# A change to a kernel

A Trainium2 kernel in Tile. Each change is traced through the code before it is run; then its result is given, and at the end why.

## The inputs

From the reference program:

~~~python
D_MODEL = 2048
BATCH = 1
SEQ = 128
DEPTH = 1
DEC_BATCH = 1
DEC_SEQ = 128
PAST_LEN = 128
GRID_W = 64
EPS = 1e-6
D_FF = 4 * D_MODEL
HG_HEADS = 8
HG_DK = 128
HG_DV = 128
HG_F = HG_HEADS * HG_DK
HG_V = HG_HEADS * HG_DV
HG_CHUNK = 16
CM_GROUPS = 8
CM_GROUP_DIM = 128
CM_W = CM_GROUPS * CM_GROUP_DIM
CM_CHUNK = 128
GDN_HEADS = 8
GDN_DK = 128
GDN_DV = 128
GDN_K = GDN_HEADS * GDN_DK
GDN_V = GDN_HEADS * GDN_DV
GDN_QKV = 2 * GDN_K + GDN_V
GDN_CHUNK = 64
CONV_K = 3
IN_SIZES = (HG_F, HG_V, HG_V, HG_F, HG_F,
            CM_W, CM_W,
            GDN_QKV, GDN_V, 2 * GDN_HEADS, 2 * GDN_HEADS,
            3 * D_MODEL)
IN_DIM = sum(IN_SIZES)
kernel_name = 'hybrid_hgrn2_gmlp_gdn_diffusion_step'
_first_inputs = setup_inputs
_narrow_inputs = setup_inputs
~~~

The reference program's inputs, by name, type and shape:

~~~text
x_prompt: float32 [1, 128, 2048]
x_sample: float32 [1, 128, 2048]
c: float32 [1, 2048]
state_hgrn: float32 [1, 1, 2, 8, 128, 128]
state_gdn: float32 [1, 1, 2, 8, 128, 128]
c_ctx: float32 [2048]
norm1_g: float32 [1, 2048]
norm2_g: float32 [1, 2048]
w_mod: float32 [1, 2048, 12288]
b_mod: float32 [1, 12288]
w_in: float32 [1, 2048, 17440]
hg_lb: float32 [1, 2, 1024]
hg_onorm_g: float32 [1, 128]
cm_vnorm_g: float32 [1, 1024]
cm_ws: float32 [1, 8, 128, 128]
cm_bs: float32 [1, 8, 128]
gdn_conv: float32 [1, 3, 3, 3072]
gdn_A_log: float32 [1, 2, 8]
gdn_dt_bias: float32 [1, 2, 8]
gdn_onorm_g: float32 [1, 128]
w_br_hg: float32 [1, 1024, 2048]
w_br_cm: float32 [1, 1024, 2048]
w_br_gdn: float32 [1, 1024, 2048]
w_out: float32 [1, 2048, 2048]
w_ff1: float32 [1, 2048, 8192]
w_ff2: float32 [1, 8192, 2048]
final_g: float32 [2048]
~~~

## The kernel

This version passes the check below. Parts that the changes do not touch are left out, as marked.

~~~python
from contextlib import ExitStack
import numpy as np
import concourse.bass as bass
import concourse.tile as tile
from concourse import mybir
F32 = mybir.dt.float32
F32R = mybir.dt.float32r
U8 = mybir.dt.uint8
AF = mybir.ActivationFunctionType
ALU = mybir.AluOpType
AX = mybir.AxisListType
P = 128
D = 2048
KT = D // P
NB = 1024
EPS = 1e-6
LOOK = 2
MARGIN = 0.6
SLACK = 0.5
TABLES = (AF.Silu, AF.Sigmoid, AF.Gelu, AF.Exp, AF.Sqrt)
HEADS = 8
W = "wait"
def _ap(t, off, dims, parts=None):
    p0 = list(t.ap[0])
    if parts is not None:
        p0[1] = parts
    return bass.AP(t.tensor, t.offset + off, [p0] + [list(d) for d in dims])
class Meter:
    def __init__(self, eng, book, key):
        self.eng, self.book, self.key, self.table = eng, book, key, None
# ... lines 31 to 57 left out
    def __init__(self, nc, book):
        self.tensor, self.scalar_m = Meter(nc.tensor, book, "pe"), Meter(nc.scalar, book, "act")
        self.vector, self.sync, self.gpsimd = Meter(nc.vector, book, "dve"), nc.sync, nc.gpsimd
        self.scalar = self.scalar_m
        self.scalar_dma = nc.scalar
class Backbone:
    def __init__(self, ctx, tc, I, O, dbg=None, stop=None):
        self.t = dict(pe=0.0, dve=0.0, act=0.0)
        self.tc, self.nc, self.I, self.O = tc, Engines(tc.nc, self.t), I, O
        self.dbg_fn, self.stop = dbg, stop
        e = ctx.enter_context
        self.cp = e(tc.tile_pool(name="cp", bufs=1))
        self.sp = e(tc.tile_pool(name="sp", bufs=1))
        self.rawp = e(tc.tile_pool(name="rawp", bufs=3))
        self.hlp = e(tc.tile_pool(name="hlp", bufs=LOOK + 1))
        self.tp = e(tc.tile_pool(name="tp", bufs=1))
        self.sm = e(tc.tile_pool(name="sm", bufs=2))
        self.psb = e(tc.tile_pool(name="psb", bufs=6, space=bass.MemoryType.PSUM))
        self.psf = e(tc.tile_pool(name="psf", bufs=1, space=bass.MemoryType.PSUM))
        self.drp = e(tc.tile_pool(name="drp", bufs=1, space=bass.MemoryType.DRAM))
        self.n = 0
        self.fillers, self.wake, self.kids = [], {}, set()
        self.background = None
# ... lines 81 to 83 left out
    def nm(self, s):
        self.n += 1
        return f"{s}_{self.n}"
    def slot(self, z, shape, dt=F32):
        n = int(np.prod(shape[1:]))
        t = self.sp.tile([P, 2080 if z in (8, 9, 10) else 2048], dt, tag=f"z{z}", name=self.nm(f"z{z}"))
        v = t[:, :n]
        if len(shape) == 3:
            v = v.rearrange("p (a b) -> p a b", a=shape[1])
        elif len(shape) == 4:
            v = v.rearrange("p (a b c) -> p a b c", a=shape[1], b=shape[2])
        return v
    def mid(self, z, shape, dt=F32):
        n = int(np.prod(shape[1:]))
        t = self.sp.tile([P, 1024], dt, tag=f"m{z}", name=self.nm(f"m{z}"))
        v = t[:, :n]
        if len(shape) == 3:
            v = v.rearrange("p (a b) -> p a b", a=shape[1])
        elif len(shape) == 4:
            v = v.rearrange("p (a b c) -> p a b c", a=shape[1], b=shape[2])
        return v
    def take(self):
        i = self.free_tmps.pop(0)
        return i, self.tp.tile([P, 512], F32, tag=f"tp{i}", name=self.nm("tp"))
    def gettmp(self):
        while not self.free_tmps:
            yield W
        return self.take()
    def puttmp(self, i):
        self.free_tmps.append(i)
    def small(self, n, tag):
        return self.sm.tile([P, n], F32, tag=tag, name=self.nm(tag))
    def getbank(self):
        while not self.free_banks:
            yield W
        i = self.free_banks.pop(0)
        return i, self.psf.tile([P, 512], F32, tag=f"f{i}", name=self.nm("pf"))
    def putbank(self, i):
        self.free_banks.append(i)
    def grab(self):
        while not self.free_banks:
            self.t["pe"] += 0.1
            for g in list(self.fillers):
                self.step(g)
        i = self.free_banks.pop(0)
        return i, self.psf.tile([P, 512], F32, tag=f"f{i}", name=self.nm("pf"))
    def dbg(self, name, ap):
        if self.dbg_fn is not None:
            self.dbg_fn(self, name, ap)
    def add(self, gen, first=False):
        n = len(self.fillers)
        if self.background in self.fillers:
            n = self.fillers.index(self.background)
        self.fillers.insert(0 if first else n, gen)
        return gen
    def pump(self, margin=MARGIN):
        t = self.t
        busy = lambda: max(t["dve"], t["act"]) >= t["pe"] + margin
        go = True
        while go and not busy():
            go = False
            for g in list(self.fillers):
                if busy():
                    break
                go |= self.step(g)
        self.fillers = [g for g in self.fillers if g not in self.dead]
    def step(self, g):
        t = self.t
        wake = self.wake.get(g, 0.0)
        if g in self.dead or wake > t["pe"] + 1e-6:
            return False
        was = dict(t)
        try:
            r = next(g)
        except StopIteration:
            self.dead.add(g)
            return False
        for k in t:
            if t[k] > was[k] and was[k] < wake:
                t[k] += wake - was[k]
        if r is not W and r >= 0:
            return True
        used = [t[k] for k in t if t[k] > was[k]]
        late = 0.0 if r is W else -r
        self.wake[g] = max([wake] + used) + (late if late or t["pe"] > was["pe"] or not used else SLACK)
        return self.wake[g] <= t["pe"] and bool(used)
    def finish(self, *gens):
        t, idle = self.t, 0
        while not all(g in self.dead for g in gens):
            was = dict(t)
            for g in list(self.fillers if idle > 3 else gens):
                while self.step(g):
                    pass
            if t == was:
                idle += 1
                t["pe"] += 0.3
            else:
                idle = 0
            for g in self.fillers:
                if g not in gens and any(g is c for c in self.kids):
                    while self.step(g):
                        pass
        self.fillers = [g for g in self.fillers if g not in self.dead]
    def together(self, *gens):
        for g in gens:
            self.kids.add(self.add(g, first=True))
        while not all(g in self.dead for g in gens):
            yield W
    def now(self, gen):
        while True:
            try:
                next(gen)
            except StopIteration as e:
                return e.value
    def drain(self, gen):
        self.finish(gen)
    def rsqrt(self, v, n, tag, scale=None):
# ... lines 201 to 208 left out
        nc.vector.scalar_tensor_tensor(out=r, in0=t, scalar=1.5, in1=r, op0=ALU.add, op1=ALU.mult)
        if scale is not None:
            nc.vector.tensor_scalar(out=r, in0=r, scalar1=scale, scalar2=None, op0=ALU.mult)
        return r
    def split(self, hi, lo, x):
        self.nc.scalar.copy(hi, x)
        self.nc.vector.tensor_tensor(out=lo, in0=x, in1=hi.bitcast(F32), op=ALU.subtract)
    def run_stream(self, steps):
# ... lines 217 to 223 left out
        def issue():
            while raws and st["dma"] < len(units):
                n = st["dma"]
                z = raws.pop(0)
                u = units[n]
                if z is None:
                    w = self.rawp.tile([P, NB], F32, tag="raw", name=self.nm("raw"))[:, :u.shape[1]]
                else:
                    w = self.slot(z, [P, NB])
                nc.sync.dma_start(w, u)
                self.tdma = max(self.tdma, t["dve"]) + 1.456e-3 * NB * u.shape[1] / 1024
                raw.append((w, self.tdma + 2, z))
                st["dma"] += 1
        def front():
            n = st["front"]
            s = steps[n]
            st["front"] += 1
            if "unit" not in s:
                return
            w, at, z = raw.pop(0)
# ... lines 244 to 246 left out
            if p is None:
                hi = self.hlp.tile([P, NB], F32R, tag="wh", name=self.nm("wh"))[:, :c]
                lo = self.hlp.tile([P, NB], F32R, tag="wl", name=self.nm("wl"))[:, :c]
# ... lines 250 to 253 left out
            hl[n] = (hi, lo, p, max(t["dve"], t["act"]))
            if z is None or st["dma"] < self.lend - 8:
                raws.append(z)
            issue()
        issue()
        before = 0.0
        for i, s in enumerate(steps):
            t["dve"], t["act"] = max(t["dve"], before), max(t["act"], before)
            while st["front"] < len(steps) and pairs:
                if st["front"] > i and raw and raw[0][1] > max(t["pe"], before) + 1.5:
                    break
                front()
            if s["kind"] == "mm":
# ... lines 267 to 270 left out
                self.pump()
                if p is None or st["dma"] < self.lend:
                    pairs.append(p)
            elif s["kind"] == "call":
                s["do"]()
    def block(self, units, nk, xh, xl, evac, orient="B", pre=None):
        nc = self.nc
        st = {}
        steps = []
        per = nk // len(units)
        nb = 4 // per
        def do(u, hi, lo):
            if u == 0:
                if pre is not None:
                    pre()
                st["b"] = [self.psb.tile([P, 512], F32, tag="b", name=self.nm("pb")) for _ in range(nb)]
            for k in range(u * per, u * per + per):
                off = (k - u * per) * (NB // per)
                ah, al = xh(k), xl(k)
                for c in range(2 * nb if orient == "B" else nb):
                    if orient == "B":
                        o = st["b"][c // 2][:, (c % 2) * 256:(c % 2) * 256 + 256]
                        w = slice(off + c * P, off + c * P + P)
                        ops = ((hi[:, w], ah), (lo[:, w], ah), (hi[:, w], al))
                        first, lastc = c % 2 == 0, c % 2 == 1
                    else:
                        o = st["b"][c]
                        w = slice((c % 2) * 512, (c % 2) * 512 + 512)
                        t = slice((c // 2) * P, (c // 2) * P + P)
                        ops = ((ah[:, t], hi[:, w]), (ah[:, t], lo[:, w]), (al[:, t], hi[:, w]))
                        first = lastc = True
                    for j, (a, b) in enumerate(ops):
                        nc.tensor.matmul(o, lhsT=a, rhs=b, start=(k == 0 and j == 0 and first),
                                         stop=(k == nk - 1 and j == 2 and lastc), skip_group_check=True)
                    if lastc:
                        self.pump()
            if u == len(units) - 1:
                t = self.t
                t["act"], t["dve"] = max(t["act"], t["pe"] - 2), max(t["dve"], t["pe"] - 2)
                evac(st["b"])
        for u in range(len(units)):
            steps.append(dict(kind="mm", unit=units[u], do=lambda hi, lo, u=u: do(u, hi, lo)))
        return steps
    def setup(self):
        nc, I = self.nc, self.I
        c = lambda name, shape, dt=F32: self.cp.tile(shape, dt, tag=name, name=name)
        self.xin = [self.slot(10, [P, 8, 256]), self.slot(11, [P, 8, 256])]
        cv = self.small(32, "cv")
        nc.sync.dma_start(cv, I["cvec"])
        for i in range(2):
            nc.sync.dma_start(self.xin[i], I["xT"][:, 8 * i:8 * i + 8, :])
        self.modc = c("modc", [P, 6, 16, 2])
        self.gs = c("gs", [P, 2, 16, 2])
        self.sel = c("sel", [4, 2])
        nc.scalar_dma.dma_start(self.sel, I["sel"])
        self.cs = c("cs", [P, 16, 2])
        nc.scalar.activation(self.cs.rearrange("p k v -> p (k v)"), cv, AF.Silu)
        self.cst = c("cst", [P, 16, 4], F32R)
        self.split(self.cst[:, :, 0:2], self.cst[:, :, 2:4], self.cs)
        self.par = c("par", [P, 402])
        nc.scalar_dma.dma_start(self.par, I["par"])
        self.ident = c("ident", [P, P])
        nc.scalar_dma.dma_start(self.ident, I["ident"])
        self.tri = c("tri", [P, 4, P])
        nc.scalar_dma.dma_start(self.tri, I["tri"])
        self.hmask = c("hmask", [P, 7, P], U8)
        self.hm = self.mid(2, [P, 7, P])
        nc.scalar_dma.dma_start(self.hm, I["hmask"])
        self.rows = c("rows", [P, 32])
        nc.scalar_dma.dma_start(self.rows, I["rows"].partition_broadcast(P))
        par = self.par
        self.bmod = par[:, 0:96].rearrange("p (c n) -> p c n", c=6)
        self.n1g, self.n2g, self.fing = par[:, 96:112], par[:, 112:128], par[:, 128:144]
        self.hlb = par[:, 144:160]
        self.hgn, self.gdnn = par[:, 160:161], par[:, 161:162]
        self.vng = par[:, 162:170]
        self.conv = par[:, 170:386].rearrange("p (n w) -> p n w", n=24)
        self.ones = c("ones", [P, P])
        nc.vector.memset(self.ones, 1.0)
        self.lb = c("lb", [P, 16])
        self.oml = c("oml", [P, 16])
    def sumsq(self, bank, x, n0, n, late=True):
        nc = self.nc
        for j in range(0, n, 2):
            i, t = yield from self.gettmp()
            nc.scalar.activation(t.rearrange("p (a b) -> p a b", a=2), x[:, j:j + 2, :], AF.Square)
            if late:
                yield W
            for h in range(2):
                k = n0 + j + h
                nc.tensor.matmul(bank[:, :256], lhsT=self.ones, rhs=t[:, 256 * h:256 * h + 256], start=(k == 0), stop=(k == 15))
            self.puttmp(i)
    def rstd(self, bank):
        nc = self.nc
        vtr = self.mid(3, [P, 3, 256])
        v, t, r = (vtr[:, j, :] for j in range(3))
        nc.vector.tensor_scalar(out=v, in0=bank[:, :256], scalar1=1.0 / D, scalar2=EPS, op0=ALU.mult, op1=ALU.add)
        yield W
        nc.scalar.activation(t, v, AF.Sqrt)
        yield W
        nc.vector.reciprocal(r, t)
        nc.vector.scalar_tensor_tensor(out=t, in0=r, scalar=-0.5, in1=r, op0=ALU.mult, op1=ALU.mult)
        nc.vector.tensor_tensor(out=t, in0=t, in1=v, op=ALU.mult)
        nc.vector.scalar_tensor_tensor(out=r, in0=t, scalar=1.5, in1=r, op0=ALU.add, op1=ALU.mult)
        return r
# ... lines 376 to 397 left out
    def newH(self):
        self.Hh = self.sp.tile([P, 16, 256], F32R, tag="Hh", name=self.nm("Hh"))
        self.Hl = self.sp.tile([P, 16, 256], F32R, tag="Hl", name=self.nm("Hl"))
    def make_gs(self, which, n0, n):
        nc = self.nc
        g = (self.n1g, self.n2g)[which]
        sc = self.modc[:, 1 if which == 0 else 4, n0:n0 + n, :]
        nc.vector.scalar_tensor_tensor(out=self.gs[:, which, n0:n0 + n, :], in0=sc, scalar=1.0,
                                       in1=g[:, n0:n0 + n].unsqueeze(2).broadcast_to([P, n, 2]),
                                       op0=ALU.add, op1=ALU.mult)
    def start_steps(self, first, second):
        nc = self.nc
        st = {}
        self.chains = {}
        def norm():
            i, b = yield from self.getbank()
            for j in range(2):
                yield from self.sumsq(b, self.xin[j], 8 * j, 8)
            yield W
            st["r"] = yield from self.rstd(b)
            self.putbank(i)
            self.newH()
            nc.vector.tensor_copy(self.hmask, self.hm)
            yield W
            mx, ex = self.small(16, "l0"), self.small(16, "l1")
            nc.vector.tensor_reduce(out=mx, in_=self.hlb.unsqueeze(2), axis=AX.X, op=ALU.max)
            nc.vector.tensor_tensor(out=ex, in0=self.hlb, in1=mx, op=ALU.subtract)
            yield W
            nc.scalar.activation(ex, ex, AF.Exp)
            yield W
            nc.vector.reciprocal(mx, ex)
            nc.vector.tensor_tensor(out=ex, in0=ex, in1=mx, op=ALU.mult)
            nc.vector.tensor_tensor(out=self.lb, in0=ex, in1=ex, op=ALU.subtract)
            nc.vector.tensor_scalar(out=self.oml, in0=self.lb, scalar1=-1.0, scalar2=1.0, op0=ALU.mult, op1=ALU.add)
        def do(db, u, hi, lo):
            if u == 0:
                if db >= 2:
                    self.finish(self.chains[db - 2])
                st[db] = self.grab()
            if (db, u) == (0, 0):
                self.add(norm())
            o = st[db][1]
            for j in range(2):
                k = 2 * u + j
                w = slice(512 * j, 512 * j + 512)
                nc.tensor.matmul(o[:4], lhsT=self.cst[:, k, :], rhs=hi[:, w], start=(k == 0), stop=False, skip_group_check=True)
                nc.tensor.matmul(o[:2], lhsT=self.cst[:, k, 0:2], rhs=lo[:, w], start=False, stop=(k == 15), skip_group_check=True)
            if u == 7:
                self.chains[db] = self.add(chain(db), first=True)
        def chain(db):
            i, b = st[db]
            row = self.mid(db % 2, [P, 512])
            nc.scalar.copy(row[:4], b[:4])
            yield W
            for t in range(4):
                nc.tensor.matmul(b[:, 2 * t:2 * t + 2], lhsT=row[:4, t * P:t * P + P], rhs=self.sel, start=True, stop=True)
            yield W
            n0 = 2 * db
            nc.vector.tensor_tensor(out=self.modc[:, 0:2, n0:n0 + 2, :],
                                    in0=b[:, 0:8].rearrange("p (c a b) -> p c a b", c=2, a=2),
                                    in1=self.bmod[:, 0:2, n0:n0 + 2].unsqueeze(3).broadcast_to([P, 2, 2, 2]), op=ALU.add)
            self.putbank(i)
            self.make_gs(0, n0, 2)
            while "r" not in st:
                yield W
            yield from self.modulate(0, n0, self.xin[n0 // 8][:, n0 % 8:n0 % 8 + 2, :], st["r"])
        steps = []
        mods = [[dict(kind="mm", unit=self.I["wmods"][db, u], do=lambda hi, lo, db=db, u=u: do(db, u, hi, lo))
                 for u in range(8)] for db in range(8)]
        wins = []
        for db in range(8):
            wins.append([dict(kind="call", do=lambda db=db: self.finish(self.chains[db])), first[2 * db]])
            wins += [[first[2 * db + 1]], [second[db]]]
        at = {8 * (g // 3 + 1) + (5, 7, 10)[g % 3]: w for g, w in enumerate(wins)}
        allm = sum(mods, [])
        for n in range(80):
            steps += allm[n:n + 1]
# ... lines 475 to 477 left out
    def mods(self, chs):
        nc = self.nc
        todo = [(ch, qt, u) for ch in chs for qt in range(4) for u in range(16)]
        raw = {}
        def issue(n):
            if n < len(todo):
                ch, qt, u = todo[n]
                raw[n] = self.rawp.tile([P, 512], F32, tag="mraw", name=self.nm("mraw"))
                nc.sync.dma_start(raw[n], self.I["wmodr"][ch - 2, qt, u])
        issue(0)
        issue(1)
        yield W
        yield W
        for n, (ch, qt, u) in enumerate(todo):
            yield W
            issue(n + 2)
            if u == 0:
                acc = self.sp.tile([P, 2, 512], F32, tag="acc", name=self.nm("acc"))
            w = raw.pop(n)
            for v in range(2):
                c = self.cs[:, u, v:v + 1]
                if u == 0:
                    nc.vector.tensor_scalar(out=acc[:, v, :], in0=w, scalar1=c, scalar2=None, op0=ALU.mult)
                else:
                    nc.vector.scalar_tensor_tensor(out=acc[:, v, :], in0=w, scalar=c, in1=acc[:, v, :],
                                                   op0=ALU.mult, op1=ALU.add)
            if u < 15:
                continue
            yield -5.0
            i, b = yield from self.getbank()
            for m in range(4):
                for v in range(2):
                    nc.tensor.matmul(b[:, 2 * m + v:2 * m + v + 1], lhsT=acc[:, v, m * P:m * P + P],
                                     rhs=self.ones[:, 0:1], start=True, stop=True)
            yield W
            nc.vector.tensor_tensor(out=self.modc[:, ch, 4 * qt:4 * qt + 4, :],
                                    in0=b[:, 0:8].rearrange("p (a b) -> p a b", a=4),
                                    in1=self.bmod[:, ch, 4 * qt:4 * qt + 4].unsqueeze(2).broadcast_to([P, 4, 2]),
                                    op=ALU.add)
            self.putbank(i)
            self.moddone.add((ch, qt))
    def head_rms(self, x4):
        nc = self.nc
# ... lines 521 to 537 left out
    def norm_gate(self, otm, gate, gcol, hi, lo):
        nc = self.nc
        yield from self.head_rms(otm)
        def part(j):
            yield W
            k, t = yield from self.gettmp()
            i, b = yield from self.getbank()
            for hh in range(2):
                for s in range(2):
                    nc.tensor.transpose(b[:, hh * 256 + s * P:hh * 256 + s * P + P], otm[:, s, 2 * j + hh, :], self.ident)
            yield W
            t = t.rearrange("p (a b) -> p a b", a=2)
            nc.vector.scalar_tensor_tensor(out=t, in0=b.rearrange("p (a b) -> p a b", a=2), scalar=gcol,
                                           in1=gate[:, 2 * j:2 * j + 2, 0:256], op0=ALU.mult, op1=ALU.mult)
            self.putbank(i)
            yield W
            nc.scalar.copy(hi[:, 2 * j:2 * j + 2, :], t)
            yield W
            nc.vector.tensor_tensor(out=lo[:, 2 * j:2 * j + 2, :], in0=t, in1=hi[:, 2 * j:2 * j + 2, :].bitcast(F32), op=ALU.subtract)
            self.puttmp(k)
        yield from self.together(*(part(j) for j in range(4)))
    def hgrn_quarter(self, qd, buf):
# ... lines 560 to 562 left out
        KS = self.mid(2 + buf, [P, 2, 512])
        KM, ST = KS[:, 0, :], KS[:, 1, :]
# ... lines 565 to 586 left out
        m = 1
        while True:
            nb = 256 // m
            nc.scalar.copy(KM, _ap(Wt, 0, [[2 * m, nb], [1536 + m, 2], [1, m]]))
# ... lines 591 to 642 left out
        for hh in range(2):
            h = 2 * qd + hh
            for s in range(2):
                sh = slice((2 * hh + s) * P, (2 * hh + s) * P + P)
                nc.tensor.matmul(b[:, sh], lhsT=ST[:, sh], rhs=self.VA[:, s, h * P:h * P + P], start=True, stop=(s == 0))
                if s == 1:
                    nc.tensor.matmul(b[:, sh], lhsT=Wt[:, 2, sh], rhs=S0[:, 0, hh, :], start=False, stop=False)
                    nc.tensor.matmul(b[:, sh], lhsT=Wt[:, 1, sh], rhs=S0[:, 1, hh, :], start=False, stop=True)
        yield W
        nc.scalar.copy(self.otA[:, :, 2 * qd:2 * qd + 2, :].rearrange("p s h d -> p h s d"),
# ... lines 653 to 655 left out
    def hgrn_pair(self, buf):
        for qd in (buf, buf + 2):
            yield from self.hgrn_quarter(qd, buf)
        self.hg_done[buf] = True
    def hgrn_out(self):
        while not all(self.hg_done):
            yield W
        self.oah, self.oal = self.slot(5, [P, 8, 256], F32R), self.slot(6, [P, 8, 256], F32R)
        yield from self.norm_gate(self.otA, self.gA, self.hgn, self.oah, self.oal)
        self.dbg("oa", self.gA)
    def qkv_evac(self, part):
        nc = self.nc
        def pre():
            self.qkv[part] = self.slot(8 + part, [P, 8, 260])
            for c in (0, 129, 194, 259):
                nc.gpsimd.memset(self.qkv[part][:, :, c:c + 1], 0.0)
        def evac(b):
            x = self.qkv[part]
            for j in range(4):
                v = b[j].rearrange("p (h t) -> p h t", h=2)
                nc.scalar.copy(x[:, 2 * j:2 * j + 2, 1:129], v[:, :, 0:128])
                nc.scalar.copy(_ap(x, 2 * j * 260 + 130, [[260, 2], [65, 2], [1, 64]]),
                               _ap(b[j], 128, [[256, 2], [64, 2], [1, 64]]))
            self.gdn_ready[part] = True
        return pre, evac
    def conv_all(self):
        nc = self.nc
        prev = None
        def first(part, h):
            y = self.sm.tile([P, 260], F32, tag="cy", name=self.nm("cy"))
            nc.scalar.activation(y[:, 1:259], self.qkv[part][:, h, 1:259], AF.Copy, scale=self.conv[:, part * 8 + h, 4:5])
            return y
        def taps(part, h, y):
            w, xh = self.conv[:, part * 8 + h, :], self.qkv[part][:, h, :]
            for j, o in ((3, 0), (5, 2)):
                nc.vector.scalar_tensor_tensor(out=y[:, 1:259], in0=xh[:, o:o + 258], scalar=w[:, j:j + 1],
                                               in1=y[:, 1:259], op0=ALU.mult, op1=ALU.add)
            for dst, src, i in ((130, 195, 2), (195, 130, 0)):
                for j in range(3):
                    nc.vector.scalar_tensor_tensor(out=y[:, dst:dst + 64], in0=xh[:, src + j - 1:src + j + 63],
                                                   scalar=w[:, 3 * i + j:3 * i + j + 1], in1=y[:, dst:dst + 64],
                                                   op0=ALU.mult, op1=ALU.add)
        def last(part, h, y):
            xh = self.qkv[part][:, h, :]
            nc.scalar.activation(xh[:, 0:128], y[:, 1:129], AF.Silu)
            nc.scalar.activation(xh[:, 128:256].rearrange("p (r c) -> p r c", r=2), _ap(y, 130, [[65, 2], [1, 64]]), AF.Silu)
        for part in range(3):
            while not self.gdn_ready[part]:
                yield W
            yield W
# ... lines 706 to 717 left out
    def heads_all(self):
        nc = self.nc
        for part in range(2):
            while not self.conv_done[part]:
                yield W
            x = self.qkv[part]
# ... lines 724 to 739 left out
            rT = self.sm.tile([P, P], F32, tag="rT", name=self.nm("rT"), bufs=1)
            nc.scalar.copy(rT[:16], b[:16, 128:256])
            self.putbank(i)
            for j in range(4):
# ... lines 744 to 751 left out
                self.putbank(i)
        while not self.conv_done[2]:
            yield W
        x = self.qkv[2]
# ... lines 756 to 765 left out
    def ab_step(self):
        nc = self.nc
        st = {}
        def do(k, hi, lo):
            if k == 0:
                st["b"] = self.psb.tile([P, 512], F32, tag="b", name=self.nm("pb"))
            for kk in range(8 * k, 8 * k + 8):
                w = slice((kk % 8) * 32, (kk % 8) * 32 + 32)
                o = st["b"][:32, 0:256]
                nc.tensor.matmul(o, lhsT=hi[:, w], rhs=self.Hh[:, kk, :], start=(kk == 0), stop=False)
                nc.tensor.matmul(o, lhsT=lo[:, w], rhs=self.Hh[:, kk, :], start=False, stop=False)
                nc.tensor.matmul(o, lhsT=hi[:, w], rhs=self.Hl[:, kk, :], start=False, stop=(kk == 15))
            if k == 1:
                self.abT = self.sm.tile([P, 256], F32, tag="abT", name=self.nm("abT"), bufs=1)
                nc.scalar.copy(self.abT[:32], st["b"][:32, 0:256])
                self.ab_ready = True
        return [dict(kind="mm", unit=self.I["wab"][k], do=lambda hi, lo, k=k: do(k, hi, lo), budget=0.4) for k in range(2)]
    def gdn_gates(self):
        nc = self.nc
        while not self.ab_ready:
            yield W
        one = lambda name, shape: self.cp.tile(shape, F32, tag=name, name=name)
# ... lines 788 to 843 left out
    def gdn_first(self, s, hp, zb):
# ... lines 845 to 847 left out
        GT = z[:, 0:512].rearrange("p (d h t) -> p d h t", d=2, h=2)
        E = z[:, 512:1024].rearrange("p (d h t) -> p d h t", d=2, h=2)
        AA = z[:, 1024:2048].rearrange("p (x d h t) -> p x d h t", x=2, d=2, h=2)
# ... lines 851 to 870 left out
        be = self.BETA[:, :, s, 2 * hp:2 * hp + 2].unsqueeze(3).broadcast_to([P, 2, 2, P])
# ... lines 872 to 874 left out
            nc.vector.tensor_tensor(out=AA[:, x], in0=_ap(b, 256 * x, [[0, 2], [P, 2], [1, P]]), in1=E, op=ALU.mult)
        self.putbank(i)
        yield W
        nc.gpsimd.dma_start(self.spill[s * 4 + hp], z[:, 1024:2048])
        m = s * 8 + 2 * hp
        for bl in range(4):
            r = slice(32 * bl, 32 * bl + 32)
            nc.scalar.copy(self.AD[r, m:m + 2, :], AA[r, 0, 0, :, r])
            for hh in range(2):
                nc.vector.transpose(self.AD[r, 16 + m + hh, :], AA[r, 0, 1, hh, r])
        yield 1.2
    def gdn_all(self):
        nc = self.nc
        while not all(g in self.dead for g in self.gdn_pre):
            yield W
        self.spill = [self.drp.tile([P, 1024], F32, tag=f"sp{g}", name=f"sp{g}") for g in range(8)]
        self.AD = self.mid(0, [P, 32, 32])
        def chain(zb):
            for g in range(zb, 8, 2):
                yield from self.gdn_first(g // 4, g % 4, zb)
        yield from self.together(chain(0), chain(1))
        N, X, T = self.mid(1, [P, 32, 32]), self.mid(2, [P, 32, 32]), self.mid(3, [P, 32, 32])
        nc.vector.transpose(N, self.AD.rearrange("p m c -> p c m"))
        nc.gpsimd.memset(X, 0.0)
        nc.gpsimd.memset(_ap(X, 0, [[33, 32]]), 1.0)
        yield 1.2
        for j in range(31):
            n, w = 31 - j, j + 1
            t = T[:, :n, :w]
            nc.vector.tensor_tensor(out=t, in0=_ap(N, (j + 1) * 32 + j, [[32, n], [0, w]]),
                                    in1=_ap(X, j * 32, [[0, n], [1, w]]), op=ALU.mult)
            nc.vector.tensor_tensor(out=X[:, j + 1:, :w], in0=X[:, j + 1:, :w], in1=t, op=ALU.subtract)
            yield 0.15 + 2.1e-3 * n * w
        nc.vector.transpose(self.AD.rearrange("p m c -> p c m"), X)
        self.XD = self.mid(1, [P, 32, 32])
        nc.vector.transpose(self.XD[:, 16:32, :], self.AD[:, 16:32, :])
        yield W
        nc.scalar.copy(self.XD[:, 0:16, :], self.AD[:, 0:16, :])
        yield W
        self.otC = self.slot(7, [P, 2, 8, P])
        self.XF = self.mid(0, [P, 2, 512])
        nc.gpsimd.memset(self.XF, 0.0)
        def chain2(zb):
            for g in range(zb, 8, 2):
                yield from self.gdn_second(1 - g // 4, g % 4, zb)
        yield from self.together(chain2(0), chain2(1))
        self.och, self.ocl = self.slot(8, [P, 8, 256], F32R), self.slot(9, [P, 8, 256], F32R)
        yield from self.norm_gate(self.otC, self.gC, self.gdnn, self.och, self.ocl)
    def gdn_second(self, s, hp, zb):
        nc = self.nc
        q, k, v = self.qkv
        z = self.slot(3 + zb, [P, 2048])
        M4 = lambda t: t.rearrange("p (d h t) -> p d h t", d=2, h=2)
        AT, AQ, L, C = (M4(z[:, 512 * j:512 * j + 512]) for j in range(4))
        ZY = self.mid(2 + zb, [P, 2, 512])
        Z, Y = M4(ZY[:, 0, :]), M4(ZY[:, 1, :])
        XF = M4(self.XF[:, zb, :])
        nc.gpsimd.dma_start(z[:, 0:1024], self.spill[s * 4 + hp])
        heads = [2 * hp, 2 * hp + 1]
        mats = [(d, hh) for d in range(2) for hh in range(2)]
        if s == 1:
            nc.gpsimd.dma_start(L, self.I["s0gd"][:, :, 2 * hp:2 * hp + 2, :])
        for bl in range(4):
            r = slice(32 * bl, 32 * bl + 32)
# ... lines 939 to 941 left out
        if s == 1:
# ... lines 943 to 968 left out
            R = lambda d, hh: Y[:, d, hh, :]
        else:
            R = lambda d, hh: v[:, heads[hh], 0:P]
# ... lines 972 to 1036 left out
    def gmlp(self):
        nc = self.nc
        while not (self.b_ready and self.gdn_gen in self.dead):
            yield W
        cm = self.slot(3, [P, 2048])
# ... lines 1042 to 1047 left out
        def part(j):
            yield W
            k, t = yield from self.gettmp()
            t = t.rearrange("p (a b) -> p a b", a=2)
            i, b = yield from self.getbank()
            for gg in range(2):
                for s in range(2):
                    nc.tensor.matmul(b[:, gg * 256 + s * P:gg * 256 + s * P + P], lhsT=self.vB[:, s, 2 * j + gg, :],
                                     rhs=wsT[:, 2 * j + gg, :], start=True, stop=True)
            yield W
            for gg in range(2):
                g = 2 * j + gg
                nc.vector.scalar_tensor_tensor(out=t[:, gg, :].rearrange("p (s t) -> p s t", s=2),
                                               in0=b[:, gg * 256:gg * 256 + 256].rearrange("p (s t) -> p s t", s=2),
                                               scalar=self.vng[:, g:g + 1],
                                               in1=bs[:, g, :].unsqueeze(1).broadcast_to([P, 2, P]),
                                               op0=ALU.mult, op1=ALU.add)
            self.putbank(i)
            nc.vector.tensor_tensor(out=t, in0=t, in1=self.uB[:, 2 * j:2 * j + 2, :], op=ALU.mult)
            yield W
            hi, lo = self.obh[:, 2 * j:2 * j + 2, :], self.obl[:, 2 * j:2 * j + 2, :]
            nc.scalar.copy(hi, t)
            yield W
            nc.vector.tensor_tensor(out=lo, in0=t, in1=hi.bitcast(F32), op=ALU.subtract)
            self.puttmp(k)
        yield from self.together(*(part(j) for j in range(4)))
    def run(self):
        nc, I = self.nc, self.I
        self.moddone = set()
        self.setup()
        hh = lambda k: self.Hh[:, k, :]
        hl = lambda k: self.Hl[:, k, :]
        flat = lambda t, j: t[:, 2 * j:2 * j + 2, :].rearrange("p a b -> p (a b)")
        self.hg_done = [False, False]
        self.gdn_ready = [False] * 3
        self.conv_done = [False] * 3
        self.qkv = [None] * 3
        self.ab_ready = self.b_ready = False
        def win(blk, **kw):
            return self.block([I["win"][blk, k] for k in range(16)], 16, hh, hl, **kw)
        def act_evac(name, z, func, j0=0):
            def evac(b):
                if j0 == 0:
                    setattr(self, name, self.slot(z, [P, 8, 256]))
                t = getattr(self, name)
                for j in range(len(b)):
                    nc.scalar.activation(flat(t, j0 + j), b[j], func)
            return evac
        def tok_evac(name, z, func):
            def evac(b):
                t = self.slot(z, [P, 2, 1024])
                for c in range(4):
                    nc.scalar.activation(t[:, c // 2, (c % 2) * 512:(c % 2) * 512 + 512], b[c], func)
                setattr(self, name, t)
            return evac
        def call(f):
            return [dict(kind="call", do=f)]
        half = lambda i: [I["winh"][i, k] for k in range(8)]
        steps = self.start_steps(win(1, evac=act_evac("FF", 1, AF.Sigmoid)),
                                 self.block(half(0), 16, hh, hl, act_evac("FB", 2, AF.Sigmoid)))
        A = self.block(half(1), 16, hh, hl, act_evac("FB", 2, AF.Sigmoid, 2))
        A += win(0, evac=tok_evac("VA", 0, AF.Copy), orient="A") + win(3, evac=act_evac("qA", 3, AF.Silu))
        self.lend = sum("unit" in s for s in steps)
        steps += call(lambda: setattr(self, "background", self.add(self.mods((2, 3, 4))))) + A
        def start_hgrn():
            self.otA = self.slot(7, [P, 2, 8, P])
            self.FA = [self.FF, self.FB]
            self.add(self.hgrn_pair(0))
            self.add(self.hgrn_pair(1))
        steps += call(start_hgrn)
        steps += win(4, evac=act_evac("gA", 4, AF.Silu))
        def start_hgrn_out():
            self.hg_gen = self.add(self.hgrn_out())
        steps += call(start_hgrn_out)
        for part in range(3):
            pre, evac = self.qkv_evac(part)
            steps += win(5 + part, pre=pre, evac=evac)
            if part == 0:
                steps += call(lambda: setattr(self, "gdn_pre", [self.add(self.conv_all()), self.add(self.heads_all()), self.add(self.gdn_gates())]))
        steps += win(8, evac=act_evac("gC", 11, AF.Silu))
        steps += self.ab_step()
        steps += call(lambda: setattr(self, "gdn_gen", self.add(self.gdn_all())))
        def gate(i, half, z):
            e = act_evac(f"gate{i}{half}", z, AF.Sigmoid)
            return win(11 + 2 * i + half, evac=lambda b: (self.finish(self.hg_gen, *self.brgen.values()), e(b)))
        self.brgen = {}
        def branch(i, half, oh, ol, order, pre=None):
            def evac(b):
                g = getattr(self, f"gate{i}{half}")
                if order == 0:
                    if half == 0:
                        self.merged = [None, None]
                    self.merged[half] = self.slot(1 + half, [P, 8, 256])
                if order == 2 and half == 0:
                    self.newH()
                for j in range(4):
# ... lines 1144 to 1147 left out
            def tail(g):
# ... lines 1149 to 1154 left out
                H = lambda t, j: t[:, 8 * half + 2 * j:8 * half + 2 * j + 2, :].rearrange("p a b -> p (a b)")
# ... lines 1156 to 1168 left out
        def start_gmlp():
            self.vB = self.vBf.rearrange("p s (g c) -> p s g c", g=8)
            self.b_ready = True
            self.gm_gen = self.add(self.gmlp())
        steps += call(start_gmlp)
        late = gate(2, 0, 0) + branch(2, 0, *oc, 1, pre=lambda: self.drain(self.gdn_gen))
        late += gate(2, 1, 0) + branch(2, 1, *oc, 1)
        late += gate(1, 0, 0) + gate(1, 1, 4)
        late += branch(1, 0, *ob, 2, pre=lambda: self.drain(self.gm_gen)) + branch(1, 1, *ob, 2)
        steps += late
        def x1_pre():
            self.x1 = [self.slot(5, [P, 8, 256]), self.slot(6, [P, 8, 256])]
            for i in range(2):
                nc.gpsimd.dma_start(self.x1[i], I["xT"][:, 8 * i:8 * i + 8, :])
        def resid(b, half, gate_ch):
            for j in range(4):
                for n in range(2):
                    for s in range(2):
                        o = self.x1[half][:, 2 * j + n, s * P:s * P + P]
                        nc.vector.scalar_tensor_tensor(out=o, in0=b[j][:, n * 256 + s * P:n * 256 + s * P + P],
                                                       scalar=self.modc[:, gate_ch, 8 * half + 2 * j + n, s:s + 1],
                                                       in1=o, op0=ALU.mult, op1=ALU.add)
        def out_evac(half):
            def evac(b):
                resid(b, half, 2)
                self.sq(half)
            return evac
        steps += call(x1_pre)
        steps += call(lambda: self.add(self.mods((5,))))
        for half in range(2):
            wo = self.block([I["wout"][half, k] for k in range(16)], 16, hh, hl, out_evac(half))
            if half == 0:
                wo = call(lambda: (self.finish(self.brgen[1, 0]), self.drain_mod(2))) + wo[:8] \
                    + call(lambda: self.finish(self.brgen[1, 1])) + wo[8:]
            steps += wo
        def norm2(c):
            if c == 0:
                self.drain_mod(3)
                self.drain_mod(4)
                self.make_gs(1, 0, 16)
                self.r2 = self.now(self.rstd(self.nb[1]))
                self.putbank(self.nb[0])
                self.newH()
                self.h2 = []
# ... lines 1213 to 1219 left out
        def ff1(g, blk):
            def pre():
                if (g, blk - 1) in self.hidgen:
                    self.finish(self.hidgen[g, blk - 1])
                if blk == 0:
                    z = (8, 9, 10, 11) if g % 2 == 0 else (0, 1, 2, 3)
                    self.hid[g] = [self.slot(i, [P, 8, 256], F32R) for i in z]
            def square(r):
                hi, lo = self.hid[g][blk], self.hid[g][2 + blk]
                for j in range(4):
                    nc.vector.tensor_tensor(out=r[:, j, :], in0=r[:, j, :], in1=r[:, j, :], op=ALU.mult)
                yield W
                for j in range(4):
                    nc.scalar.copy(flat(hi, j), r[:, j, :])
                yield W
                for j in range(4):
                    nc.vector.tensor_tensor(out=flat(lo, j), in0=r[:, j, :], in1=flat(hi, j).bitcast(F32), op=ALU.subtract)
            def evac(b):
                r = self.slot(4 if blk == 0 else 7, [P, 4, 512])
                for j in range(4):
                    nc.scalar.activation(r[:, j, :], b[j], AF.Relu)
                self.hidgen[g, blk] = self.add(square(r), first=True)
            steps = self.block([I["wff1"][2 * g + blk, k] for k in range(16)], 16, hh, hl, evac, pre=pre)
            if g == 0 and blk == 0:
                out = call(lambda: norm2(0))
                for k, s in enumerate(steps):
                    out += [s]
                    if k % 2 == 0 and k // 2 + 1 < 8:
                        out += call(lambda c=k // 2 + 1: norm2(c))
                return out
            return steps
        def ff2(g, half):
            def evac(b):
                if g == 0:
                    self.drain_mod(5, (2 * half, 2 * half + 1))
                resid(b, half, 5)
                if g == 3:
                    self.sq(half)
            return self.block([I["wff2"][g, half, k] for k in range(16)], 16, lambda k: self.hid[g][k // 8][:, k % 8, :],
                              lambda k: self.hid[g][2 + k // 8][:, k % 8, :], evac,
                              pre=lambda: self.finish(self.hidgen[g, 0], self.hidgen[g, 1]))
# ... lines 1261 to 1263 left out
        steps += ff1(3, 0) + ff1(3, 1) + ff2(2, 0) + ff2(2, 1) + ff2(3, 0) + ff2(3, 1)
        if self.stop is not None:
            steps = steps[:self.stop]
        self.run_stream(steps)
        self.finish(*self.fillers)
        if self.stop is not None:
            return
        r = self.now(self.rstd(self.nb[1]))
        self.putbank(self.nb[0])
        for c in range(4):
# ... lines 1274 to 1278 left out
    def sq(self, half):
        if half == 0:
            self.nb = self.grab()
            self.sqgen = self.add(self.sumsq(self.nb[1], self.x1[0], 0, 8), first=True)
        else:
            self.finish(self.sqgen, self.add(self.sumsq(self.nb[1], self.x1[1], 8, 8, late=False), first=True))
    def drain_mod(self, ch, qts=range(4)):
        while not all((ch, qt) in self.moddone for qt in qts):
            self.t["pe"] += 0.3
            for g in list(self.fillers):
                while self.step(g):
                    pass
def _blocks(w, nb=NB):
    k, n = w.shape
    return np.ascontiguousarray(w.reshape(k // P, P, n // nb, nb).transpose(2, 0, 1, 3))
def _cols(v):
    return v.reshape(-1, P).T
def layout(x_prompt, x_sample, c, state_hgrn, state_gdn, c_ctx, norm1_g, norm2_g, w_mod, b_mod, w_in,
# ... lines 1297 to 1300 left out
    A = {}
# ... lines 1302 to 1318 left out
    A["sel"] = np.tile(np.eye(2, dtype=f), (2, 1))
# ... lines 1320 to 1342 left out
_OUTS = {"yT": (P, KT, 256), "sthg": (P, 2, HEADS, P), "stgd": (P, 2, HEADS, P)}
def kernel(**inputs):
    import concourse.bacc as _bacc
    from concourse.bass_utils import run_bass_kernel_spmd as _run
    arrays = layout(**{k: np.asarray(v) for k, v in inputs.items()})
    nc = _bacc.Bacc("TRN2", target_bir_lowering=False, num_devices=1)
    I = {k: nc.dram_tensor(f"in_{k}", v.shape, mybir.dt.from_np(v.dtype), kind="ExternalInput").ap() for k, v in arrays.items()}
    O = {k: nc.dram_tensor(f"out_{k}", s, F32, kind="ExternalOutput").ap() for k, s in _OUTS.items()}
# ... lines 1351 to 1359 left out
~~~

## The check

Each version is built for the chip and then run in the instruction-level simulator with its race detector on. The run must end, and the outputs must be finite and agree with the reference within bounds. A version can fail by a data race, a semaphore race, a deadlock, NaN or inf, wrong values, a read of memory that it has not written, or a refusal by the build. The simulator fills memory that was never written with NaN and refuses most reads of bytes that still belong to an earlier tile. Tile gives a tile its slot at its first write; tiles of one tag take their slots in the order in which the code first writes them, while other ready work may be reordered; a deadlock over slots is found when the kernel is built.

## Change 1, to the kernel above

~~~diff
--- before.py
+++ after.py
@@ -412,11 +412,12 @@
         def norm():
             i, b = yield from self.getbank()
             for j in range(2):
-                yield from self.sumsq(b, self.xin[j], 8 * j, 8)
-            yield W
+                yield from self.sumsq(b, self.xin[j], 8 * j, 8, late=False)
             st["r"] = yield from self.rstd(b)
             self.putbank(i)
             self.newH()
+        def bounds():
+            yield W
             nc.vector.tensor_copy(self.hmask, self.hm)
             yield W
             mx, ex = self.small(16, "l0"), self.small(16, "l1")
@@ -429,13 +430,14 @@
             nc.vector.tensor_tensor(out=ex, in0=ex, in1=mx, op=ALU.mult)
             nc.vector.tensor_tensor(out=self.lb, in0=ex, in1=ex, op=ALU.subtract)
             nc.vector.tensor_scalar(out=self.oml, in0=self.lb, scalar1=-1.0, scalar2=1.0, op0=ALU.mult, op1=ALU.add)
+        self.now(norm())
         def do(db, u, hi, lo):
             if u == 0:
                 if db >= 2:
                     self.finish(self.chains[db - 2])
                 st[db] = self.grab()
-            if (db, u) == (0, 0):
-                self.add(norm())
+            if (db, u) == (6, 0):
+                self.add(bounds())
             o = st[db][1]
             for j in range(2):
                 k = 2 * u + j
@@ -490,6 +492,8 @@
         yield W
         for n, (ch, qt, u) in enumerate(todo):
             yield W
+            while self.hold:
+                yield W
             issue(n + 2)
             if u == 0:
                 acc = self.sp.tile([P, 2, 512], F32, tag="acc", name=self.nm("acc"))
@@ -887,6 +891,7 @@
         nc = self.nc
         while not all(g in self.dead for g in self.gdn_pre):
             yield W
+        self.hold = True
         self.spill = [self.drp.tile([P, 1024], F32, tag=f"sp{g}", name=f"sp{g}") for g in range(8)]
         self.AD = self.mid(0, [P, 32, 32])
         def chain(zb):
@@ -920,6 +925,7 @@
         yield from self.together(chain2(0), chain2(1))
         self.och, self.ocl = self.slot(8, [P, 8, 256], F32R), self.slot(9, [P, 8, 256], F32R)
         yield from self.norm_gate(self.otC, self.gC, self.gdnn, self.och, self.ocl)
+        self.hold = False
     def gdn_second(self, s, hp, zb):
         nc = self.nc
         q, k, v = self.qkv
@@ -1073,7 +1079,7 @@
         yield from self.together(*(part(j) for j in range(4)))
     def run(self):
         nc, I = self.nc, self.I
-        self.moddone = set()
+        self.moddone, self.hold = set(), False
         self.setup()
         hh = lambda k: self.Hh[:, k, :]
         hl = lambda k: self.Hl[:, k, :]
~~~

### Trace

1. The diff, hunk by hunk.
 - `norm()` calls `sumsq(..., late=False)` and loses two yields. It touches one psf bank, the tp temporaries, m3, and the handles Hh and Hl.
 - `bounds()` is split off. It holds the `hmask` copy out of `self.hm` (tag m2), the l0 and l1 smalls, `self.lb` and `self.oml`.
 - `self.now(norm())` runs while `start_steps` builds its list. `self.add(bounds())` comes at (6,0).
 - `mods` yields while `self.hold` is set, before `issue(n + 2)`. It touches tags mraw (3 slots) and acc (1 slot).
 - `gdn_all` sets `hold` once `gdn_pre` is dead and clears it after `norm_gate`.
 - `run` initialises `hold` to False before `setup`.

2. Does `now(norm())` find its names? `run` calls `self.setup()` first. That makes `self.xin` (z10, z11) with DMAs into both, `self.ones` with a memset, and `self.hm`, `self.par` and `self.hlb`. `start_steps` is called after it, and `st = {}` is set before the call to `norm`. The tile reads follow the traced DMAs, so each Square waits for its DMA. Closed.

3. Could `now` spin for ever? It loops `next(gen)` with no other generator running. `getbank` yields only when `free_banks` is empty, and no earlier printed line takes a bank. `gettmp` yields only when `free_tmps` is empty, and each `sumsq` trip returns its own temporary with `puttmp(i)`. The initial lists are in lines 81 to 83, left out. The old `norm` used the same lists, and now nothing competes for them. It closes with one bank and one temporary in use at a time.

4. The matmul group in the norm. For j=0 in the first call, k=0 and 1, with start at k==0. For j=6 in the second call, k=8+6+1=15, which is the stop. All 16 go to `bank[:, :256]`, and no other group is opened in that bank before `putbank(i)`. The old bank sat beside `st[0]` in a different tag; now db 0 grabs only afterwards. `late=False` removes a yield between Square and matmul, but the matmul still reads tile t after its traced write. The tp tag is rewritten by the next Square only after its release. Correct.

5. `rstd` writes v, t and r in m3, and `st["r"]` stays live until the last modulate of db 7. Printed users of m3 (`hgrn_quarter` with buf 1, `gdn_all`, `gdn_second`) start later. Row tiles use `db % 2`, so m0 and m1. The `bounds` body does not touch m3. Inside `chain`, `while "r" not in st` is now false at once, and modulate gets n0=0, 6 and 14 for db 0, 3 and 7. `newH` has made Hh and Hl before any chain. Modulate's own lines are left out.

6. The later read of m2: does anything write m2 between setup and `bounds`? Earlier, `norm` ran from `st["r"]` to the `hmask` copy with no yield, so the copy preceded every modulate. Now chains 0 to 4 at least have been forced to finish before (6,0), since `finish(self.chains[4])` comes just ahead. An m2 allocation inside modulate or in the pairs of `run_stream` would break this, but those lines are left out. The printed ones allocate m0 and m1 for rows, m3 for rstd, and m2 next in `hgrn_quarter` with buf 0. No printed conflict.

7. Is `bounds` done before its readers? `hmask`, `lb` and `oml` have no printed reader before the scan stage, and `hgrn_pair` is added only in `start_hgrn`. `bounds` is added at (6,0), the 49th modulation unit. After it come 15 more modulation units, their windows, then A with 8+16+16 units of matmuls, each calling `pump`. `bounds` has four W yields, so five steps. `pump` walks `self.fillers` in order, and `bounds` stands ahead of both scans. Were it not finished, the m2 rewrite in KS would come before the copy. Five short steps over more than 50 pumped units leave wide room. The l0 and l1 smalls are each used once there with two buffers. Closed as far as the meter can be read.

8. Can `hold` stop a caller for ever? It is set only in `gdn_all` and cleared on its last line. The forced waits on `mods` are `drain_mod(2)` before wout, then 3, 4 and 5. `branch(2, 0, ...)` has `pre=lambda: self.drain(self.gdn_gen)`, which runs in `late`, before `steps += call(x1_pre)`. So `hold` is False by the first `drain_mod`. A held `mods` yields W with no time used, `step` returns False, and `while self.step(g)` ends. `finish(gdn_gen)` adds 0.3 to pe on idle turns, so wake times pass.

9. What does a held `mods` keep? At the loop head its bank has already been returned by `putbank(i)`, or was never taken in this trip. It keeps raw[n] and raw[n+1] in mraw, and perhaps a part-filled acc. `gdn_all` uses sp tags z3, z4, z7 to z11 and m0 to m3, and psf banks: neither mraw nor acc. A bank cannot be withheld, since the only yields with pending bank work are after `getbank`, outside the hold loop, and these proceed. Closed.

10. Does the delay let two `mods` generators overlap? `mods((2, 3, 4))` has 3×4×16 = 192 trips, and `mods((5,))` is added before wout. Both share acc (1 slot) and mraw (3 slots). If the first were in mid-accumulation when the second wrote its acc, the second acc would wait for the first's u=15, while raws 0 and 1 of the second hold two of three mraw slots: a slot cycle. So the first must end on time by pacing alone.

11. Rough pacing. A trip costs two Vector operations of 512 fp32, at (58+512)/0.96, about 0.6 us each, so 192 trips cost near 230 us. A full window block has 384 matmuls of 256 columns, about 41 us at 2.4 GHz, against some 18 us of subtracts. After the gdn drain there remain three gates and roughly two blocks' worth of branches, near 200 us of matmul, leaving perhaps 100 us of Vector time less gmlp and tails. That covers about 80 trips. Before the hold, A and the scan, gA, q, k, v and gC blocks span over 300 us in which `pump` gives `mods` turns. Completion looks plausible but not assured, as Meter costs and the tails are left out.

12. Weighing. The early norm, the split `bounds` and the release of `hold` all close. The riskiest new access is the late `hmask` copy from m2, closed in printed code by the next m2 use standing in `hgrn_quarter`. The remaining danger is the overlap of step 10, which would show as a slot deadlock at build. The printed lines do not establish it, so a pass is the more likely forecast.

Verdict before the run: it passes the check (chance of passing: 69 in 100).

### Result

The version deadlocked.

~~~text
DeadlockException: Deadlock detected!
Tile acc_1824_13654 (needed by I-13655, InstTensorScalarPtr from kernel.py::55) is waiting for a slot of tag 'acc' of pool 'sp' (bufs=1); all of that tag's slots are held by acc_1775_13273.
Tile mraw_1819_13624 (needed by I-13625, InstDMACopy from kernel.py::488) is waiting for a slot of tag 'mraw' of pool 'rawp' (bufs=3); all of that tag's slots are held by mraw_1809_13552, mraw_1810_13554, mraw_1815_13590.
If the tiles on a line above must be live at the same time, raise bufs= for their tag or give some of them another tag.
  line 1357, in kernel: with tile.TileContext(nc) as tc, ExitStack() as ctx, tc.manual_schedule():
~~~

## Trying a fix

Step 10 found it: acc_1824, likely the `mods((5,))` accumulator, waits for acc_1775 of `mods((2, 3, 4))`; mraw_1809 and mraw_1810 fit its first two raws, and mraw_1819 finds no slot. The second generator must wait for the first to end before `issue(0)`; extra slots would leave the overlap.

~~~diff
--- before.py
+++ after.py
@@ -487,4 +487,6 @@
                 raw[n] = self.rawp.tile([P, 512], F32, tag="mraw", name=self.nm("mraw"))
                 nc.sync.dma_start(raw[n], self.I["wmodr"][ch - 2, qt, u])
+        while chs == (5,) and self.background not in self.dead:
+            yield W
         issue(0)
         issue(1)
~~~

Channel 5 now writes neither `mraw` nor `acc` until the first generator is in `self.dead`, and `hold` and the early norm stay. The wait cannot last: `drain_mod(5)` steps every filler, the first generator included, and `hold` is False by then. The risk is a fault that the deadlock hid in the left-out tails or norm lines; the added wait holds no bank or temporary, so that weighs little. Chance of passing: 85 in 100.

The patched version passed the check.

The passing run confirms that keeping channel 5 back until the first `mods` generator is dead removes the slot cycle. The patch cures the fault and keeps `hold`, `bounds` and the early norm, whose hunks no run tested alone. It gives up any prefetch of channel 5's raw tiles beside the last trips of channel 4. The printed code shows no third call of `mods` to mend. The patched version was not run on a chip.

## Why change 1 failed

The deciding rule is the check's own: tiles of one tag are first written in code order, and a deadlock over slots is found at the build. A first write to a tag with one slot waits for the last use of the tile that holds it, and the build deadlocks where that use cannot come first. Here the last use of `acc_1775` needs further raw tiles, and `mraw_1819`, by its number one of them, finds no slot. Two of the three slots hold the newer generator's first raws, which are used only from its `acc` write on. The third holds `mraw_1815`, by its number a raw of the older generator, whose use is traced after that write. The kernel before change 1 had no hold, and in its printed lines only pacing guarded against this cycle.

On a chip. The build stops while the instructions are being ordered, so no program exists and nothing reaches a chip.

The trace in hindsight. Step 11 let the danger go on "Completion looks plausible but not assured", and step 12 forecast a pass. Its estimate fitted about 80 of 192 trips after the hold, so about 112 earlier trips were assumed and not counted. It also gave the background generator a share of the earlier span without checking `busy()` or the generators ahead of it.

Two printed facts weighed the other way. Before the call that adds `self.mods((5,))`, no printed line waits for channels 2 to 4: `drain_mod(2)` comes afterwards, and 3 and 4 wait until `norm2`. And `add` uses `n = self.fillers.index(self.background)`, so the new generator is inserted ahead of the unfinished one and gets its turn first. Step 8 asked whether callers could spin, not whether the held work would be finished in time. The patched version puts an explicit wait where the code had relied on pacing.

To carry over. When a change pauses a background generator, check whether a later generator that draws on the same tag's slots is started after an explicit wait for the first, or only after it by pacing. Check also where the filler list places the newcomer.
